# Program-order pinning of the output-projection weight splits and of the residual accumulations

A Trainium2 kernel in Tile, reviewed for correctness before it was run.

## The reference

~~~python
import math
import jax, jax.numpy as jnp
from jax import lax
import numpy as np
D_MODEL = 1024
BATCH = 1
SEQ = 1024
DEPTH = 1
CHUNK = 64
HEAD_DIM = 64
N_HEADS_A = 8
N_HEADS_B = 8
WIDTH_A = N_HEADS_A * HEAD_DIM
WIDTH_B = N_HEADS_B * HEAD_DIM
LEFT_CHUNKS = 8
BAND = (LEFT_CHUNKS + 1) * CHUNK
REL_CLIP = 256
N_REL = 2 * REL_CLIP + 1
SB_BLOCK = 128
D_FF = -(-8 * D_MODEL // (3 * 256)) * 256
IN_COLS = 3 * WIDTH_A + 3 * WIDTH_B + 2 * D_MODEL
DEEPNORM_ALPHA = (2 * DEPTH) ** 0.25
DEEPNORM_BETA = (8 * DEPTH) ** -0.25
LN_EPS = 1e-5
kernel_name = "hybrid_chunk_relbias_stickbreaking_deepnorm"
def layer_norm(x, g, b):
    xf = x.astype(jnp.float32)
    mu = jnp.mean(xf, axis=-1, keepdims=True)
    var = jnp.mean(jnp.square(xf - mu), axis=-1, keepdims=True)
    y = (xf - mu) * lax.rsqrt(var + LN_EPS) * g.astype(jnp.float32) + b.astype(jnp.float32)
    return y.astype(x.dtype)
def chunk_band_attention(q, k, v, rel_bias):
    B, S, H, dh = q.shape
    nc = S // CHUNK
    qc = q.reshape(B, nc, CHUNK, H, dh)
    pad = ((0, 0), (LEFT_CHUNKS * CHUNK, 0), (0, 0), (0, 0))
    kp = jnp.pad(k, pad).reshape(B, nc + LEFT_CHUNKS, CHUNK, H, dh)
    vp = jnp.pad(v, pad).reshape(B, nc + LEFT_CHUNKS, CHUNK, H, dh)
    kb = jnp.concatenate([kp[:, j:j + nc] for j in range(LEFT_CHUNKS + 1)], axis=2)
    vb = jnp.concatenate([vp[:, j:j + nc] for j in range(LEFT_CHUNKS + 1)], axis=2)
    scores = jnp.einsum('bcqhd,bckhd->bhcqk', qc, kb).astype(jnp.float32) / math.sqrt(dh)
    i = jnp.arange(CHUNK)[:, None]
    p = jnp.arange(BAND)[None, :]
    dist = LEFT_CHUNKS * CHUNK + i - p
    idx = jnp.clip(dist, -REL_CLIP, REL_CLIP) + REL_CLIP
    bias = rel_bias.astype(jnp.float32)[:, idx]
    valid = (jnp.arange(nc)[:, None] + jnp.arange(BAND)[None, :] // CHUNK - LEFT_CHUNKS) >= 0
    scores = scores + bias[None, :, None, :, :]
    scores = jnp.where(valid[None, None, :, None, :], scores, -jnp.inf)
    probs = jax.nn.softmax(scores, axis=-1).astype(v.dtype)
    out = jnp.einsum('bhcqk,bckhd->bcqhd', probs, vb)
    return out.reshape(B, S, H * dh)
def stick_breaking_attention(q, k, v):
    B, S, H, dh = q.shape
    nb = S // SB_BLOCK
    scale = 1.0 / math.sqrt(dh)
    qb = q.reshape(B, nb, SB_BLOCK, H, dh).transpose(1, 0, 2, 3, 4)
    key_pos = jnp.arange(S)
    def one_block(args):
        q_blk, blk = args
        z = jnp.einsum('bqhd,bshd->bhqs', q_blk, k).astype(jnp.float32) * scale
        t = blk * SB_BLOCK + jnp.arange(SB_BLOCK)
        causal = (key_pos[None, :] < t[:, None])[None, None]
        log_keep = jnp.where(causal, jax.nn.log_sigmoid(-z), 0.0)
        suffix = lax.cumsum(log_keep, axis=3, reverse=True) - log_keep
        log_w = jnp.where(causal, jax.nn.log_sigmoid(z) + suffix, -jnp.inf)
        w = jnp.exp(log_w).astype(v.dtype)
        return jnp.einsum('bhqs,bshd->bqhd', w, v)
    out = lax.map(one_block, (qb, jnp.arange(nb)))
    return out.transpose(1, 0, 2, 3, 4).reshape(B, S, H * dh)
def setup_inputs(seed: int = 0) -> dict:
    key = jax.random.key(seed)
    ks = jax.random.split(key, 16)
    D = D_MODEL
    x = jax.random.normal(ks[0], (BATCH, SEQ, D), jnp.float32)
    w_in = jax.random.normal(ks[1], (DEPTH, D, IN_COLS), jnp.float32) * D ** -0.5
    col_scale = jnp.concatenate([
        jnp.ones((2 * WIDTH_A,)), jnp.full((WIDTH_A,), DEEPNORM_BETA),
        jnp.ones((2 * WIDTH_B,)), jnp.full((WIDTH_B,), DEEPNORM_BETA),
        jnp.ones((2 * D,))]).astype(jnp.float32)
    w_in = w_in * col_scale
    b_gate = 0.01 * jax.random.normal(ks[2], (DEPTH, 2 * D), jnp.float32)
    rel_bias = 0.1 * jax.random.normal(ks[3], (DEPTH, N_HEADS_A, N_REL), jnp.float32)
    w_proj_a = jax.random.normal(ks[4], (DEPTH, WIDTH_A, D), jnp.float32) * WIDTH_A ** -0.5
    w_proj_b = jax.random.normal(ks[5], (DEPTH, WIDTH_B, D), jnp.float32) * WIDTH_B ** -0.5
    w_out = jax.random.normal(ks[6], (DEPTH, D, D), jnp.float32) * (D ** -0.5 * DEEPNORM_BETA)
    ln1_g = 1.0 + 0.02 * jax.random.normal(ks[7], (DEPTH, D), jnp.float32)
    ln1_b = 0.02 * jax.random.normal(ks[8], (DEPTH, D), jnp.float32)
    w_ffn_in = jax.random.normal(ks[9], (DEPTH, D, 2 * D_FF), jnp.float32) * D ** -0.5
    w_ffn_out = jax.random.normal(ks[10], (DEPTH, D_FF, D), jnp.float32) * (D_FF ** -0.5 * DEEPNORM_BETA)
    ln2_g = 1.0 + 0.02 * jax.random.normal(ks[11], (DEPTH, D), jnp.float32)
    ln2_b = 0.02 * jax.random.normal(ks[12], (DEPTH, D), jnp.float32)
    return {"x": x, "w_in": w_in, "b_gate": b_gate, "rel_bias": rel_bias,
            "w_proj_a": w_proj_a, "w_proj_b": w_proj_b, "w_out": w_out,
            "ln1_g": ln1_g, "ln1_b": ln1_b, "w_ffn_in": w_ffn_in,
            "w_ffn_out": w_ffn_out, "ln2_g": ln2_g, "ln2_b": ln2_b}
def reference(x, w_in, b_gate, rel_bias, w_proj_a, w_proj_b, w_out,
              ln1_g, ln1_b, w_ffn_in, w_ffn_out, ln2_g, ln2_b):
    B, S, D = x.shape
    split_pts = np.cumsum([WIDTH_A, WIDTH_A, WIDTH_A, WIDTH_B, WIDTH_B, WIDTH_B, D]).tolist()
    for l in range(DEPTH):
        h = x @ w_in[l]
        qa, ka, va, qb, kb, vb, ga, gb = jnp.split(h, split_pts, axis=-1)
        heads_a = lambda t: t.reshape(B, S, N_HEADS_A, HEAD_DIM)
        heads_b = lambda t: t.reshape(B, S, N_HEADS_B, HEAD_DIM)
        y_a = chunk_band_attention(heads_a(qa), heads_a(ka), heads_a(va), rel_bias[l]) @ w_proj_a[l]
        y_b = stick_breaking_attention(heads_b(qb), heads_b(kb), heads_b(vb)) @ w_proj_b[l]
        gate_a = jax.nn.sigmoid(ga + b_gate[l, :D])
        gate_b = jax.nn.sigmoid(gb + b_gate[l, D:])
        mix = (gate_a * y_a + gate_b * y_b) @ w_out[l]
        x = layer_norm(DEEPNORM_ALPHA * x + mix, ln1_g[l], ln1_b[l])
        gu = x @ w_ffn_in[l]
        g, u = jnp.split(gu, 2, axis=-1)
        ffn = (jax.nn.silu(g) * u) @ w_ffn_out[l]
        x = layer_norm(DEEPNORM_ALPHA * x + ffn, ln2_g[l], ln2_b[l])
    return x
_drawn_inputs = setup_inputs
def setup_inputs(seed=0):
    import zlib
    import numpy as np
    out = dict(_drawn_inputs(seed))
    spreads = {}
    factors = {'b_gate': 64.0,
     'rel_bias': 8.0,
     'w_proj_a': 3.309,
     'ln1_g': 2.749,
     'ln1_b': 2.86,
     'ln2_g': 7.991,
     'ln2_b': 8.159}
    for name, (base, spread) in spreads.items():
        noise = np.random.default_rng([zlib.crc32(name.encode()), seed]).standard_normal(out[name].shape)
        drawn = base * np.exp(spread * noise) if base else spread * noise
        out[name] = __import__('jax').numpy.asarray(drawn.astype(out[name].dtype))
    for name, factor in factors.items():
        out[name] = (out[name] * factor).astype(out[name].dtype)
    return out
~~~

## The kernel before

This version passed the check below.

Parts that the change does not touch are left out, as marked.

~~~python
from contextlib import ExitStack
import numpy as np
import concourse.bacc as _bacc
import concourse.bass as bass
import concourse.tile as tile
from concourse import bass_utils, mybir
from concourse.masks import make_identity
from concourse._compat import with_exitstack
F32 = mybir.dt.float32
F32R = mybir.dt.float32r
AF = mybir.ActivationFunctionType
ALU = mybir.AluOpType
PSUM = bass.MemoryType.PSUM
DRAM = bass.MemoryType.DRAM
P = 128
S = 1024
D = 1024
KT = D // P
DH = 64
N_PAIR = 4
N_REL = 513
D_FF = 2816
NF = D_FF // P
ALPHA = 2.0 ** 0.25
EPS = 1e-5
BIG = 1e30
HW = 512
LO, HI = slice(0, HW), slice(HW, 2 * HW)
LAG = 2
LEAD = ((6, 8, 9, 9, 10, 10, 11, 11, 12, 12, 13, 13), (7, 8, 9, 9, 10, 10, 11, 11, 12, 12, 13, 14))
FILL = (18, 18, 18, 18, 18, 18, 18, 34, 40, 40, 39, 39, 40, 38, 38, 38)
AHEAD = 8
SLOTS = dict(bw=9, pt=4, yt=3, qs=2, kh=2, kl=2, v=2, gt=3, kp=4, op=8, xt=16)
BANKS = dict(mm=2, sc=2, tr=3, pv=1)
@with_exitstack
def hybrid_trunk_kernel(ctx: ExitStack, tc, x, xt, w_first, w_v, w_in, b_gate, rel_bias, w_proj,
                        w_out, ln1_g, ln1_b, w_ffn_in, w_ffn_out, ln2_g, ln2_b, out):
    nc = tc.nc
    cst = ctx.enter_context(tc.tile_pool(name="cst", bufs=1))
    sml = ctx.enter_context(tc.tile_pool(name="sml", bufs=4))
    ps = ctx.enter_context(tc.tile_pool(name="ps", bufs=1, space=PSUM))
    dr = ctx.enter_context(tc.tile_pool(name="dr", bufs=1, space=DRAM))
    pool = ctx.enter_context(tc.tile_pool(name="slots", bufs=1))
    def slot(tag, name, dtype=F32):
        return pool.tile([P, 1024], dtype, tag=tag, name=name, bufs=SLOTS[tag])
# ... lines 46 to 49 left out
    QKV = ("qs", "kh", "kl", "v")
    def bank(tag, name):
        return ps.tile([P, HW], F32, tag=tag, name=name, bufs=BANKS[tag])
    def dram(name, n):
        return [dr.tile([P, 1024], F32, name=f"{name}{i}") for i in range(n)]
# ... lines 55 to 57 left out
    ident = cst.tile([P, P], F32, name="ident")
    make_identity(nc, ident)
    neghalf = cst.tile([P, 1], F32, name="neghalf")
    nc.gpsimd.memset(neghalf, -0.5)
    bg = cst.tile([P, 16], F32, name="bg")
    q_dr = [dr.tile([2 * P, S], F32, name=f"q_dr{i}") for i in range(8)]
    k_dr = [dr.tile([2 * P, S], F32, name=f"k_dr{i}") for i in range(8)]
    v_dr = [dr.tile([P, 8192], F32, name=f"v_dr{i}") for i in range(2)]
# ... lines 66 to 70 left out
    SEVEN = [(f0, f0 + 2) for f0 in (2, 6, 10, 14)]
    ORDER = (1, 2, 6, 5, 7, 3, 4)
    s_dr = [[dram(f"s_dr{g}_{hf}_", 7) for hf in range(2)] for g in range(4)]
    rel_dr = dr.tile([8, 896], F32, name="rel_dr")
# ... lines 75 to 85 left out
    def prep_left(W, nm, src, tag="op", raw="gt"):
        L = W["L"] = slot(raw, f"wL{nm}")
# ... lines 88 to 99 left out
    def right_sums_b(W, nm, tag):
        sub = ALU.subtract
        L, R = W["L"], W["R"]
# ... lines 103 to 131 left out
    def pair_steps(nm, W, ops, c, done, xtag="mm"):
        st = {}
        def begin(key, tag, p):
            st[key] = bank(tag, f"{key}{nm}")
            product(st[key], W, ops, p, True)
        def add(dst, src):
            added[:] = [nc.vector.tensor_tensor(dst, src, dst, ALU.add)]
        def p1():
            begin("sx", xtag, 1)
            nc.scalar.copy(c("11"), st["sx"])
        def p2():
            begin("sy", "sc", 2)
            add(c("11"), st["sy"])
            done("11", None)
        def p6():
# ... lines 147 to 151 left out
        def p7():
            product(st["sx"], W, ops, 7, False)
            add(c("22"), st["sx"])
            done("22", None)
        def p3():
            product(st["sz"], W, ops, 3, False)
            add(c("12"), st["sz"])
            done("12", None)
        def p4():
# ... lines 161 to 167 left out
    V_AT = 5
    work.insert(V_AT, ("v",))
    N_GATE, N_SQUASHED = 5, 4
# ... lines 171 to 188 left out
    warm = cst.tile([P, 256], F32, name="warm")
    nc.vector.memset(warm, 0.0)
    warm_ps = bank("mm", "warm")
    for _ in range(4):
        mm(warm_ps[:, 0:256], warm[:, 0:P], warm, start=True, stop=True)
    xh, xl = [], []
    for k in range(KT):
# ... lines 196 to 204 left out
    def in_order(instructions):
        for ins in instructions:
            tc.keep_in_program_order(ins)
    for j in range(4):
        dma(w0raw[j // 2][:, (LO, HI)[j % 2]], w_first[j])
# ... lines 210 to 219 left out
    def s_sums(kt):
        a_lo, a_hi, b_lo, b_hi = (x_part(k, cs) for k in (kt, kt + 4) for cs in (LO, HI))
        s24 = slot("kp", f"s24_{kt}")
        put = nc.vector.tensor_tensor
        put(b_hi, a_hi, b_hi, ALU.add)
        put(s24[:, LO], b_hi, a_lo, ALU.subtract)
        put(s24[:, HI], b_lo, s24[:, LO], ALU.subtract)
# ... lines 227 to 248 left out
    def project_plain(i):
# ... lines 250 to 265 left out
        def take():
            for side, (scale, d) in enumerate(((-0.125, q_dr), (1.0, k_dr))):
                h = cycle(("qs", "kl"), f"hi{side}_{i}", F32R)
                t = cycle(("qs", "kl"), f"lo{side}_{i}")
                for half in (LO, HI):
                    acc = accs[side, half.start]
                    nc.scalar.activation(h[:, half], acc, AF.Copy, scale=scale)
                    nc.vector.scalar_tensor_tensor(t[:, half], acc, scale,
                                                   h[:, half].bitcast(F32),
                                                   ALU.mult, ALU.subtract)
                store_hl(d[pair], h, t)
        return take
    def project(i):
# ... lines 279 to 286 left out
        def out_qk(side):
            scale = (-0.125 if pair < 4 else 0.125) if side == "1" else 1.0
            t = tl[side]
            h = cycle(QKV, f"hi{side}_{i}", F32R)
            nc.scalar.activation(h, t, AF.Copy, scale=scale)
            nc.vector.scalar_tensor_tensor(t, t, scale, h.bitcast(F32), ALU.mult, ALU.subtract)
            d = (q_dr, k_dr)[side == "2"]
            store_hl(d[pair], h, t)
# ... lines 295 to 320 left out
    def v_prepare(p):
        put, sub = nc.vector.tensor_tensor, ALU.subtract
        v_ops[p] = []
        for h in range(2):
            X, U, Z, Y = (v_src[n][h] for n in range(4))
# ... lines 326 to 338 left out
    def v_steps():
# ... lines 340 to 352 left out
        def step(p, following):
            accs = by if p in (2, 5, 3) else bx
            first = p in (1, 2, 5)
            def run():
# ... lines 357 to 362 left out
                for h in range(2):
                    for j in range(4):
                        for i in range(2):
# ... lines 366 to 368 left out
                            for n, (a, b) in enumerate(((xh_, wh), (xh_, wl), (xl_, wh))):
                                mm(accs[j], a, b, start=(first and kt == n == 0),
                                   stop=(kt == 3 and n == 2), skip_group_check=True)
                for j in range(4):
                    acc = spread(accs[j])
# ... lines 374 to 380 left out
                    else:
                        nc.vector.tensor_tensor(raw, acc, raw, ALU.add)
                        done(name, j, raw)
            return run
# ... lines 385 to 419 left out
    def begin_w(srcs, name, raw, hl, lo_eng, in_turn=False):
        r = raw(f"wr_{name}")
        srcs = srcs if isinstance(srcs, list) else [(slice(0, 1024), srcs)]
        for cs, src in srcs:
            ins = dma(r[:, cs], src)
            if in_turn:
                tc.keep_in_program_order(ins)
        def end(tied=False):
            hi = hl(f"wh_{name}", F32R)
            lo = hl(f"wl_{name}", F32R)
            for ins in (nc.scalar.copy(hi, r),
                        lo_eng.tensor_tensor(lo, r, hi.bitcast(F32), ALU.subtract)):
                if tied:
                    tc.keep_in_program_order(ins)
            return hi, lo
        return end
# ... lines 436 to 439 left out
    def sum_wo(j):
        put, sub = nc.vector.tensor_tensor, ALU.subtract
        x_, y_, z_, u_ = (cycle(QKV, f"wo{n}r{j}") for n in ("11", "12", "21", "22"))
        for t, n in ((x_, "11"), (y_, "12"), (u_, "22"), (z_, "21")):
            dma(t, wo_src[n][j])
# ... lines 445 to 546 left out
    def scores(name, hd, b, c0, n):
        q = hd["qs"][:, b * P:(b + 1) * P]
        ksl = slice(b * P + c0, b * P + c0 + n)
        sc = bank("sc", name)
        mm(sc[:, 0:n], q, hd["kh"][:, ksl], start=True, stop=False)
        mm(sc[:, 0:n], q, hd["kl"][:, ksl], start=False, stop=True)
        return sc
    def weight_tiles(nm, g):
# ... lines 555 to 558 left out
    def rel_bias_tile(hd):
# ... lines 560 to 562 left out
        dma(braw[:, 0:640],
            bass.AP(tensor=src.tensor, offset=src.offset, ap=[[1, P], [1, 640]]))
        def end(tied=True):
            bias = hd["bias"] = slot("kp", f"bias{head}")
            ins = nc.scalar.activation(bias[:, 0:640], braw[:, 0:640][:, ::-1], AF.Copy, scale=-1.0)
            if tied:
                tc.keep_in_program_order(ins)
            eng = nc.vector if tied else nc.gpsimd
            eng.memset(bias[0:DH, 576:640], BIG)
# ... lines 572 to 577 left out
    def soft_block(hd, b, s):
# ... lines 579 to 581 left out
        st = sml.tile([P, 4], F32, name=f"st_{nm}", tag="st", bufs=8)
        cuts = [(0, 320), (320, 320)] if w == 640 else [(0, w)]
        for i, (c0, n) in enumerate(cuts):
            sc = scores(f"sc_{nm}_{i}", hd, b, c0, n)
            nc.vector.tensor_tensor_reduce(
                out=s[:, c0:c0 + n], in0=sc[:, 0:n], in1=bias[:, c0:c0 + n],
                op0=ALU.add, op1=ALU.min, scale=1.0,
                scalar=(3.0e38 if i == 0 else st[:, 0:1]), accum_out=st[:, i:i + 1])
        flush_soft()
        m = len(cuts) - 1
        nc.scalar.activation(s[:, 0:w], s[:, 0:w], AF.Exp, bias=st[:, m:m + 1],
                             scale=-1.0, accum_out=st[:, 2:3])
        def divide():
            nc.vector.reciprocal(st[:, 3:4], st[:, 2:3])
            nc.gpsimd.tensor_scalar(s[:, 0:w], s[:, 0:w], st[:, 3:4], 0.0, ALU.mult, ALU.add)
        undivided.append(divide)
    aside = []
# ... lines 599 to 604 left out
    def stick_block(hd, b, be):
# ... lines 606 to 612 left out
        for c0, n in cuts:
            sc = scores(f"sc_{nm}_{c0}", hd, b, c0, n)
            e = c0 + n
            m0 = max(c0, 1)
            nc.scalar.activation(kp[:, c0:e], sc[:, 0:n], AF.Sigmoid, scale=-1.0)
            nc.scalar.activation(be[:, m0:e], sc[:, m0 - c0:n], AF.Sigmoid)
            if c0 == 0:
                nc.vector.tensor_tensor_scan(kp[:, 0:e], kp[:, 0:e], ident_ps()[:, 0:e], 0.0,
                                             ALU.mult, ALU.add)
            else:
                nc.vector.tensor_tensor_scan(kp[:, c0:e], kp[:, c0:e], ident_ps()[:, 0:n],
                                             kp[:, c0 - 1:c0], ALU.mult, ALU.bypass)
            nc.gpsimd.tensor_tensor(be[:, m0:e], be[:, m0:e], kp[:, m0 - 1:e - 1], ALU.mult)
    later = []
    def value_steps(hd, g, wt):
# ... lines 628 to 634 left out
        for i, kb in enumerate(kbs):
# ... lines 636 to 639 left out
            def turn(kb=kb, lo_q=lo_q, hi_q=hi_q, n=n, pts=pts):
# ... lines 641 to 646 left out
                pts.append(pt)
            def mult(i=i, kb=kb, lo_q=lo_q, n=n, pts=pts):
                v = hd["v"]
                if i == 0:
# ... lines 651 to 656 left out
                if last:
# ... lines 658 to 660 left out
                    if hd["i"] == 7:
                        nc.scalar.copy(yt[r, gs], pv[0][DH:P])
                        nc.vector.tensor_tensor(yt[r, gs], pv[0][0:DH], yt[r, gs], ALU.add)
                        if h == 1:
                            if g == 0:
                                yh[7], yl[7] = (slot("xt", f"y{p}7", F32R) for p in "hl")
                            split(yh[7][:, gs], yl[7][:, gs], yt[:, gs])
                    else:
# ... lines 669 to 673 left out
                        dma(other[r, gs], both[(DH, 0)[h]:(P, DH)[h], gs])
                        def add():
                            nc.gpsimd.tensor_tensor(yt[r, gs], yt[r, gs], yv[r, gs], ALU.add)
                            if h == 1 and g == 1:
                                if hd["i"] > 4:
                                    for n, cs in ((6, LO), (8, HI)):
                                        later.append([n, lambda cs=cs: split_y(hd["i"], yt, cs)])
                                else:
                                    dma(y_dr[hd["i"]], yt)
                        later.append([3 + hd["br"], add])
            steps.append((turn, mult))
        return steps
    def fill_all():
        w = first_w
        got = []
        for i in range(first_gate, 15):
            end = begin_gate(i + 1, nc.gpsimd)
            yield from gate(i, w, lambda: got.append(end(True)))
            w = got.pop()
        end = begin_proj(0, 0)
        ends = {}
        pieces = []
        def freed(k):
            if k < 4:
                ends[k] = begin_y(k)
            if 1 < k < 6:
                ends[k - 2](LO)
                pieces.append(lambda: ends[k - 2](HI))
            elif k > 5:
                pieces.pop(0)()
        yield from gate(15, w, lambda: None, freed)
        w = end()
        gates = {0: begin_gA(0)}
        for cc in range(4):
            if cc < 3:
                end = begin_proj(0, cc + 1)
            for j in range(2):
                c = 2 * cc + j
                t = gates.pop(c)
                squash(t, c, 0)
                if c < 7:
                    gates[c + 1] = begin_gA(c + 1)
                for hf, cs in enumerate((LO, HI)):
                    acc = bank("mm", f"yAps{c}_{hf}")
                    if j == 1 and hf == 0 and cc < 3:
                        got.append(end())
                    for k in range(4):
                        ks = slice(j * HW + k * P, j * HW + (k + 1) * P)
                        for n, (lw, rx) in enumerate(((w[0], yh), (w[0], yl), (w[1], yh))):
                            mm(acc, lw[:, ks], rx[k][:, cs], start=(k == n == 0),
                               stop=(k == 3 and n == 2))
                            yield 1.0
                        if k == 1 and pieces:
                            pieces.pop(0)()
                    nc.vector.tensor_tensor(t[:, cs], acc, t[:, cs], ALU.mult)
                if c < KEEP:
                    dma(m_dr[c], t)
                else:
                    kept[c] = t
                if c == 0:
                    end_y = begin_y(4)
                elif c < 3:
                    end_y((LO, HI)[c - 1])
            if cc < 3:
                w = got.pop()
    def begin_proj(br, cc):
        hl = [slot("op", f"wy{p}{br}_{cc}", F32R) for p in "hl"]
        for d, t in zip(wp_dr[4 * br + cc], hl):
            dma(t.bitcast(F32), d)
        return lambda: hl
    def begin_gA(c):
        t = slot("gt", f"gA{c}")
        dma(t, g_dr[2 * c])
        return t
    KEEP, kept = 5, {}
    yh, yl = [None] * 8, [None] * 8
    def begin_y(i):
        raw = slot("op", f"yraw{i}")
        dma(raw, y_dr[i])
        return lambda cs: split_y(i, raw, cs)
    def split_y(i, raw, cs):
        if yh[i] is None:
            yh[i] = slot("xt", f"yh{i}", F32R)
            yl[i] = slot("xt", f"yl{i}", F32R)
        hi, lo = yh[i][:, cs], yl[i][:, cs]
        tc.keep_in_program_order(nc.scalar.copy(hi, raw[:, cs]))
        tc.keep_in_program_order(
            nc.gpsimd.tensor_tensor(lo, raw[:, cs], hi.bitcast(F32), ALU.subtract))
    def squash(t, c, br):
        col = br * 8 + c
        if c >= N_SQUASHED:
            tc.keep_in_program_order(
                nc.scalar.activation(t, t, AF.Sigmoid, bias=bg[:, col:col + 1]))
    fill = fill_all()
    state = dict(t=0.0, done=False)
    def fill_until(t):
        while state["t"] < t and not state["done"]:
            try:
                state["t"] += next(fill)
            except StopIteration:
                state["done"] = True
    heads = []
    for i in range(8):
        ytile = []
        def yt_of(i=i, ytile=ytile):
            if not ytile:
                ytile.append(slot("yt", f"yt{i}"))
            return ytile[0]
        for h in range(2):
            heads.append(dict(br=i // 4, h=h, n=(i % 4) * 2 + h, yt=yt_of, i=i))
    wunits, vsteps = [], []
    for hd in heads:
        for g in range(2):
            box = []
            for j in range(4):
                def unit(hd=hd, g=g, j=j, box=box):
                    if j == 0:
                        box.extend(weight_tiles(f"{'ab'[hd['br']]}{hd['n']}_{g}", g))
                    (soft_block, stick_block)[hd["br"]](hd, 4 * g + j, box[j])
                wunits.append(unit)
            for st in range(8 - 4 * g):
                vsteps.append((hd, g, st, box))
    wo = {}
    def begin_wo(name, raws, tag):
        ends = [begin_w((wt_dr if name in wt_dr else wo_src)[name][j], f"o{name}_{j}", of(raw),
                        of(tag), nc.vector, True) for j, raw in enumerate(raws)]
        def end():
            wo[name] = [end_j() for end_j in ends]
        return end
    def wo_op(name, kt):
        cs = (LO, HI)[kt % 2]
        return tuple(t[:, cs] for t in wo[name][kt // 2])
    wi = 0
    pend = []
    steps_of = {}
    nhead = 12
    goal = 0.0
    for hd in heads[:2]:
        load_qk(hd)
    heads[0]["end_bias"](False)
    load_v(heads[0])
    for si, (hd, g, st, box) in enumerate(vsteps):
        hidx, pos = si // nhead, si % nhead
        if hidx < 14 and pos == 8:
            load_qk(heads[hidx + 2])
            if hidx < 6:
                later.append([3, heads[hidx + 2]["end_bias"]])
        if pos == 4:
            if hidx < 15:
                load_v(heads[hidx + 1])
            else:
                next_w = begin_proj(1, 3)()
                end_11, end_21 = (begin_wo(name, raws, "xt")
                                  for name, raws in (("11", ("qs", "kh")), ("21", ("kl", "v"))))
        if hidx == 15 and pos == 10:
            end_11()
        early = hd["br"] == 0 and st == LAG - 1 and len(pend) == LAG
        if early and g == 1:
            pend.pop(0)()
        while wi < min(hidx * 8 + LEAD[hd["br"]][pos], len(wunits)):
            wunits[wi]()
            wi += 1
        if si == 0:
            goal += AHEAD
            heads[1]["end_bias"](False)
            fill_until(goal)
        if st == 0:
            steps_of[(hidx, g)] = value_steps(hd, g, box)
        turn, mult = steps_of[(hidx, g)][st]
        for item in list(later):
            item[0] -= 1
            if item[0] == 0:
                later.remove(item)
                item[1]()
        turn()
        last = goal
        goal += FILL[hidx] / nhead
        fill_until(0.5 * (last + goal))
        if early and g == 0:
            pend.pop(0)()
        pend.append(mult)
        wait = hd["br"] == 0 and st == LAG
        while len(pend) > LAG + wait:
            pend.pop(0)()
        fill_until(goal)
    for m_ in pend:
        m_()
    fill_until(1e9)
    m_high = [None] * 8
    raw_22 = slot("pt", "m22")
    m_first = [slot(tag, f"m1_{kt}", F32R) for kt, tag in enumerate(("yt", "yt", "yt", "pt"))]
    m_ab = [[None] * 4 for _ in range(2)]
    acc_t = []
    def quarter(q):
        return slice(q * 2 * P, (q + 1) * 2 * P)
    def m_sums(kt, a, b):
        put, sub = nc.vector.tensor_tensor, ALU.subtract
        g, (q0, q1, q2, q3) = m_first[kt], (quarter(q) for q in range(4))
        split(g[:, q2], g[:, q3], b[:, q0])
        nc.scalar.copy(raw_22[:, quarter(kt)], b[:, q1])
        put(b[:, q1], a[:, q1], b[:, q1], ALU.add)
        put(a[:, q1], a[:, q0], a[:, q1], sub)
        put(a[:, q0], b[:, q1], a[:, q0], sub)
        put(b[:, q0], b[:, q0], a[:, q0], sub)
        for n, t in enumerate((a, b)):
            o = m_ab[n][kt] = slot("bw", f"m{'ab'[n]}_{kt}", F32R)
            split(o[:, LO], o[:, HI], t[:, LO])
    def more_acc(tag):
        tt = len(acc_t)
        acc_t.append(slot(tag, f"acc{tt}"))
        dma(acc_t[tt], x[tt * P:(tt + 1) * P, :])
    def m_op(p, kt):
        if p in (1, 2):
            q = 0 if p == 1 else 2
            return m_first[kt][:, quarter(q)], m_first[kt][:, quarter(q + 1)]
        if p == 4:
            return tuple(t[:, quarter(kt)] for t in ops_22)
        o, q = {6: (m_ab[0], 0), 7: (m_ab[0], 1), 3: (m_ab[1], 0), 5: (m_ab[1], 1)}[p]
        return o[kt][:, quarter(q)], o[kt][:, quarter(q + 2)]
    m_raw = {}
    def high(c):
        t = m_high[c] = cycle(QKV, f"mo{c}", F32R)
        split(t[:, LO], t[:, HI], m_raw[c][:, HI])
    for n, c in enumerate((6, 7, 5, 4, 2, 3, 1, 0)):
# ... lines 898 to 909 left out
        for hf, cs in enumerate((LO, HI)):
            acc = bank(("sc", "mm")[hf], f"yBps{c}_{hf}")
            mm3(acc, [(w[0][:, ks], w[1][:, ks], yh[4 + k][:, cs], yl[4 + k][:, cs])
                      for k, ks in ((k, slice((c % 2) * HW + k * P, (c % 2) * HW + (k + 1) * P))
                                    for k in range(4))])
            nc.vector.tensor_tensor(gB[:, cs], acc, gB[:, cs], ALU.mult)
            nc.vector.tensor_tensor(mA[:, cs], gB[:, cs], mA[:, cs], ALU.add)
        m_raw[c] = mA
        if c < 4:
# ... lines 919 to 939 left out
    def layer_norm(t, g, b, name, quick, done=lambda cs: None, n_st=2):
        st = sml.tile([P, 24], F32, name=f"bn_{name}", tag="bn")
        mv = sml.tile([P, 3], F32, name=f"mv_{name}", tag="mv")
# ... lines 943 to 945 left out
        nc.vector.bn_aggr(mv[:, 0:2], st[:, 0:6 * n_st])
        nc.vector.tensor_scalar(mv[:, 2:3], mv[:, 1:2], EPS, None, ALU.add)
        nc.gpsimd.tensor_tensor(mv[:, 2:3], mv[:, 2:3], neghalf, ALU.pow)
        nc.vector.scalar_tensor_tensor(t, t, mv[:, 0:1], g, ALU.subtract, ALU.mult)
        if quick:
            for cs in (LO, HI):
                nc.vector.scalar_tensor_tensor(t[:, cs], t[:, cs], mv[:, 2:3], b[:, cs],
                                               ALU.mult, ALU.add)
                done(cs)
        else:
            nc.scalar.activation(t, t, AF.Copy, scale=mv[:, 2:3])
            nc.gpsimd.tensor_tensor(t, t, b, ALU.add)
            done(slice(0, D))
    ops_1 = {p: [] for p in range(1, 8)}
    x1raw, x1low, ops_21 = [], [], []
    def x1_operands(hf, acc_t):
        for kt in range(4):
            tps = []
            for k in (kt, kt + 4):
                tp = bank("tr", f"x1ps{hf}_{k}")
                for j in range(4):
                    ins = tr(tp[:, j * P:(j + 1) * P],
                             acc_t[4 * hf + j][:, k * P:(k + 1) * P], ident)
                    if j == k == 0:
                        tc.keep_in_program_order(ins)
                tps.append(tp)
            if hf == 0:
# ... lines 973 to 986 left out
                x1low.append(low)
        if hf == 0:
            return
        put, sub = nc.vector.tensor_tensor, ALU.subtract
        def split_two(src, pa, pb, tags, kt):
            h = cycle(tags, f"x1S{pa}{pb}h_{kt}", F32R)
            l = cycle(tags, f"x1S{pa}{pb}l_{kt}", F32R)
            split(h, l, src)
            ops_1[pa].append((h[:, LO], l[:, LO]))
            ops_1[pb].append((h[:, HI], l[:, HI]))
        for kt in range(4):
            raw, low = x1raw[kt], x1low[kt]
            put(low[:, HI], low[:, LO], low[:, HI], ALU.add)
            put(low[:, LO], raw[:, LO], low[:, LO], sub)
            put(raw[:, LO], low[:, HI], raw[:, LO], sub)
            put(raw[:, HI], raw[:, HI], raw[:, LO], sub)
            split_two(raw, 6, 3, ("xt",), kt)
        for kt in range(4):
            split_two(x1low[kt], 7, 5, QKV, kt)
    g1 = bcast(ln1_g, slot("kp", "ln1g"))
    b1 = bcast(ln1_b, slot("kp", "ln1b"))
    Wf = [dict() for _ in range(NF)]
    def left_f(f):
        prep_left(Wf[f], f"f{f}", w_ffn_in[f], "bw" if f == 2 else "op")
    def right_f(f):
        prep_right(Wf[f], f"f{f}", w_ffn_in[NF + f], "bw")
        if f > 1:
            prep_last(Wf[f], f"f{f}", "op")
    def plain_half(half, x1, between=lambda: None):
        accs = []
        for key, tag in (("hl", "mm"), ("hr", "sc")):
            accs.append(bank(tag, f"plain{key}_{half.start}f"))
            wh, wl = Wf[0][key]
            mm3(accs[-1], [(wh[:, k * P:(k + 1) * P], wl[:, k * P:(k + 1) * P], *x1[k])
                           for k in (0, 4, 1, 5, 2, 6, 3, 7)])
            if key == "hl":
                between()
        gt0, h0 = first_h
        nc.scalar.activation(gt0[:, half], accs[0], AF.Silu)
        nc.vector.tensor_tensor(h0[:, half], accs[1], gt0[:, half], ALU.mult)
    def plain_rest():
        plain_half(HI, ops_21 + ops_1[4])
        dma(h_dr[0], first_h[1])
    def up_steps(f):
        tl = {}
        def c(name):
            if name == "12":
                if "h" not in tl:
                    tl["h"] = cycle(("yt", "yt", "yt", "bw"), f"h{f}")
                return tl["h"][:, LO]
            if "t" not in tl:
                tl["t"] = slot(("yt", "yt", "bw")[f] if f < 3 else "kp", f"gt{f}")
            return tl["t"][:, LO if name == "11" else HI]
        def done(name, acc):
            if name == "11":
                nc.scalar.activation(c("11"), c("11"), AF.Silu)
            elif name == "12":
                nc.vector.tensor_tensor(c("12"), c("12"), c("11"), ALU.mult)
            elif name == "21":
                h = tl["h"]
                nc.scalar.activation(h[:, HI], acc, AF.Silu)
                nc.vector.tensor_tensor(h[:, HI], h[:, HI], c("22"), ALU.mult)
                if f in pair_of:
                    h_tiles[f] = h
                    if f % 2:
                        pieces.extend(left_sums(f - 1))
                else:
                    dma(h_dr[f], h)
        return pair_steps(f"f{f}", Wf[f], ops_1, c, done, "pv" if f == 2 else "mm")
    pair_of = {f + d: (g, i) for g, fs in enumerate(SEVEN) for i, f in enumerate(fs)
               for d in range(2)}
    h_tiles, pieces = {}, []
    def left_sums(f):
        g, i = pair_of[f]
        a, b = h_tiles.pop(f), h_tiles.pop(f + 1)
        def out(p, src):
            def piece():
                o = slot("op", f"sl{f}_{p}", F32R)
                o4 = o.rearrange("p (t k c) -> p t k c", t=2, k=2)
                split(o4[:, :, 0, :], o4[:, :, 1, :], src.rearrange("p (t c) -> p t c", t=2))
                for hf, cs in enumerate((LO, HI)):
                    dma(s_dr[g][hf][ORDER.index(p)][:, i * HW:(i + 1) * HW],
                        o[:, cs].bitcast(F32))
            return piece
        def put(dst, in0, in1, op):
            return lambda: nc.vector.tensor_tensor(dst, in0, in1, op)
        a_lo, a_hi, b_lo, b_hi = a[:, LO], a[:, HI], b[:, LO], b[:, HI]
        return [out(1, a_lo), out(4, b_hi),
                put(b_hi, a_hi, b_hi, ALU.add), put(a_hi, a_lo, a_hi, ALU.subtract),
                out(5, b_hi), put(a_lo, b_hi, a_lo, ALU.subtract), out(2, b_lo),
                out(7, a_hi), put(b_lo, b_lo, a_lo, ALU.subtract), out(6, a_lo), out(3, b_lo)]
    def next_piece(i):
        if pieces:
            pieces.pop(0)()
    def take_in(tt, cs, acc, scale=ALPHA):
        nc.vector.scalar_tensor_tensor(acc_t[tt][:, cs], acc_t[tt][:, cs], scale, acc,
                                       ALU.mult, ALU.add)
    def norm_1(tt, quick):
        layer_norm(acc_t[tt], g1, b1, f"1_{tt}", quick)
        dma(x1_dr[tt], acc_t[tt])
    bx, by = {}, {}
    for p in (1, 2, 6, 5, 3, 7, 4):
        first = p in (1, 2, 5)
        name = {1: "11", 2: "21", 3: "22", 4: "t4", 5: "t1", 6: "t2", 7: "t3"}[p]
        t0, cs, scale = {1: (0, LO, ALPHA), 2: (0, LO, 1.0), 6: (0, HI, ALPHA), 5: (2, HI, ALPHA),
                         3: (0, HI, 1.0), 7: (2, HI, 1.0), 4: (2, LO, ALPHA)}[p]
        for j in range(2):
            accs = by if p in (2, 5, 3) else bx
            if first:
                accs[j] = bank({1: "mm", 2: "sc", 5: "tr"}[p], f"ops{p}_{j}")
            for kt in range(4):
                lh, ll = (t[:, j * P:(j + 1) * P] for t in m_op(p, kt))
                wh, wl = wo_op(name, kt)
                for n, (a, b) in enumerate(((lh, wh), (lh, wl), (ll, wh))):
                    mm(accs[j], a, b, start=(first and kt == n == 0), stop=(kt == 3 and n == 2),
                       skip_group_check=True)
            take_in(t0 + j, cs, accs[j], scale)
            if p in (3, 4):
                norm_1(t0 + j, False)
        if p == 1:
            high(last_c)
            end_t1()
            end_t3 = begin_wo("t3", ("gt", "bw"), "op")
        elif p == 2:
            end_22()
            end_t4 = begin_wo("t4", ("gt", "gt"), "op")
            ops_22 = [slot("yt", f"m22{q}", F32R) for q in "hl"]
            split(*ops_22, raw_22)
            for _ in range(2):
                more_acc("pt")
        elif p == 6:
            end_t3()
        elif p == 5:
            end_t4()
        elif p == 3:
            for tag in ("yt", "yt", "yt", "bw"):
                more_acc(tag)
            end_12 = begin_wo("12", ("gt", "gt"), "xt")
    left_f(0)
    R0 = slot("gt", "wRf0")
    dma(R0, w_ffn_in[NF])
    Wf[0]["hr"] = split_w(R0, "wrf0", "bw")
    left_f(1)
    right_f(1)
    for hf, cs in enumerate((LO, HI)):
        for tt in range(4, 8):
            acc = bank(("mm", "sc")[hf], f"ops{tt}_{hf}")
            o = (tt - 4) * P
            pairs = []
            for blk in range(2):
                for kt in range(4):
                    t = m_high[(kt + 4, kt)[blk]]
                    pairs.append((t[:, o:o + P], t[:, HW + o:HW + o + P],
                                  *wo_op(f"{blk + 1}{hf + 1}", kt)))
            mm3(acc, pairs)
            take_in(tt, cs, acc)
            if hf == 0 and tt == 5:
                end_12()
            if hf == 1:
                norm_1(tt, tt > 5)
                if tt == 4:
                    x1_operands(0, acc_t)
        if hf == 0:
            left_f(2)
    first_h = []
    def second_half():
        x1_operands(1, acc_t)
        first_h.extend(slot("yt", n) for n in ("gt0", "h0"))
    plain_half(LO, ops_1[1] + ops_1[2], second_half)
    prep_last(Wf[1], "f1", "op")
    run_pairs([up_steps(f) for f in range(1, NF)], lambda i: left_f(i + 1) if i > 1 else None,
              lambda i: right_f(i + 1), first=2, aside=next_piece, then=plain_rest)
    acc_t = [slot("op", f"x1_{tt}") for tt in range(8)]
    def load_plain(f0, f1, tags):
        hs = []
        take = lambda name, dtype: cycle(tags, name, dtype)
        for f in range(f0, f1):
            hs.append(load_w(h_dr[f], f"h{f}", of("gt"), take, nc.vector) +
                      load_w(w_ffn_out[f * P:(f + 1) * P, :], f"fo{f}", of("gt"), take,
                             nc.vector))
        return hs
    def down_plain(hs, tt, evac, cuts=((0, HW), (HW, D))):
        ts_ = slice(tt * P, (tt + 1) * P)
        for n, (c0, c1) in enumerate(cuts):
            cs = slice(c0, c1)
            acc = bank(("mm", "tr", "sc")[n], f"fps{hs[0][0].name}_{tt}_{n}")[:, 0:c1 - c0]
            mm3(acc, [(hh[:, ts_], hl[:, ts_], oh[:, cs], ol[:, cs]) for hh, hl, oh, ol in hs])
            evac(acc_t[tt][:, cs], acc)
    def add_to(dst, acc):
        nc.vector.tensor_tensor(dst, acc, dst, ALU.add)
    def right_sums(g, Ws, tags):
        def take(name):
# ... lines 1179 to 1189 left out
        for f, W in zip(SEVEN[g], Ws):
            L, R = load(f, "gt", LO), load(f, "yt", HI)
# ... lines 1192 to 1212 left out
    def down_seven(g, hf, Ws, ls, between):
# ... lines 1214 to 1216 left out
        for p in ORDER:
            for j in range(2):
                tt = 2 * hf + j
                nm = f"{g}_{tt}"
                up, lo = acc_t[tt], acc_t[tt + 4]
                if p == 1:
                    bx[j] = bank(("mm", "tr")[hf], f"dx{nm}")
# ... lines 1224 to 1241 left out
    LEFT = ("bw",) * 4 + ("kp",) + ("bw",) * 5 + ("kp",) * 3
# ... lines 1243 to 1246 left out
    for tt in range(8):
        dma(acc_t[tt], x1_dr[tt])
        down_plain(first, tt, lambda dst, acc: nc.vector.scalar_tensor_tensor(
            dst, dst, ALPHA, acc, ALU.mult, ALU.add))
        for _ in range(2):
            with tc.issue_after(added[0].ins):
# ... lines 1253 to 1264 left out
    for tt in range(8):
        end = tt == 7
        down_plain(last, tt, add_to, ((0, HW), (HW, 768), (768, D)) if end else ((0, HW), (HW, D)))
        layer_norm(acc_t[tt], *norm2, f"2_{tt}", end,
                   lambda cs: dma(out[tt * P:(tt + 1) * P, cs], acc_t[tt][:, cs]),
                   4 if end else 2)
def granules(w):
# ... lines 1272 to 1292 left out
def kernel(**inputs):
# ... lines 1294 to 1296 left out
    ap = {n: nc.dram_tensor(f"in_{n}_dram", a.shape, mybir.dt.from_np(a.dtype),
                            kind="ExternalInput").ap() for n, a in arrs.items()}
    o = nc.dram_tensor("out_0_dram", (1, S, D), F32, kind="ExternalOutput").ap()
# ... lines 1300 to 1305 left out
~~~

## The change

The change stops the scheduler from moving two groups of instructions around the output projection. The hi/lo splits of every `w_out` operand, made through `begin_wo`, are now tied on ScalarE and VectorE. Each `take_in`, which adds a projection result from PSUM into `acc_t`, is tied on VectorE. The arithmetic is unchanged; the aim is a steadier instruction order between the last attention heads and the first layer norm.

~~~diff
--- before.py
+++ after.py
@@ -797,9 +797,9 @@
     def begin_wo(name, raws, tag):
         ends = [begin_w((wt_dr if name in wt_dr else wo_src)[name][j], f"o{name}_{j}", of(raw),
                         of(tag), nc.vector, True) for j, raw in enumerate(raws)]
         def end():
-            wo[name] = [end_j() for end_j in ends]
+            wo[name] = [end_j(True) for end_j in ends]
         return end
     def wo_op(name, kt):
         cs = (LO, HI)[kt % 2]
         return tuple(t[:, cs] for t in wo[name][kt // 2])
@@ -1078,10 +1078,10 @@
     def next_piece(i):
         if pieces:
             pieces.pop(0)()
     def take_in(tt, cs, acc, scale=ALPHA):
-        nc.vector.scalar_tensor_tensor(acc_t[tt][:, cs], acc_t[tt][:, cs], scale, acc,
-                                       ALU.mult, ALU.add)
+        t = acc_t[tt][:, cs]
+        tc.keep_in_program_order(nc.vector.scalar_tensor_tensor(t, t, scale, acc, ALU.mult, ALU.add))
     def norm_1(tt, quick):
         layer_norm(acc_t[tt], g1, b1, f"1_{tt}", quick)
         dma(x1_dr[tt], acc_t[tt])
     bx, by = {}, {}
~~~

## The check

The check is the build for the chip, then a run in the instruction-level simulator with its race detector on. The run must end, and the outputs must be finite and agree with the reference within bounds. The ways it can end:

A. it passes
B. a data race: two accesses to the same memory (SBUF, PSUM or DRAM) that nothing orders, a PSUM bank conflict among them
C. a semaphore race: a wait that different increments can meet, or an increment or clear that is not ordered with a wait and can change what the wait sees
D. deadlock or hang: instructions wait on each other for ever, whether the build finds the cycle, the simulator stops, or the run times out
E. NaN or inf turns up in an output or on the way
F. wrong values: finite, but they differ from the reference by more than the check allows
G. a read of memory that was never written or still holds another tile's data, or an access out of bounds
H. the build refuses the kernel: no space, an operand or instruction that the hardware rules do not allow, or a check of the builder such as low-precision accumulation
I. the chip stops the program with an error

## The review, before the run

**Values, shapes, dtypes.** `take_in` computes the same expression through a view named `t`. `end_j(True)` issues the same copy and subtraction. Operands, scales and dtypes are unchanged, so numerics, uninitialised reads and bounds stay as in the passing version.

**Races and semaphores.** Tile still derives every wait from tile accesses, and a tie only adds ordering. PSUM banks and `start`/`stop` flags are untouched.

**What a tie adds.** In `x1_operands` only one transpose per half is tied (`if j == k == 0`), among untied matmuls. That is useful only if a tied instruction is held behind untied work traced earlier on its engine. The Trainium skill's PSUM page calls the ScalarE and VectorE queues strict FIFO. A tie is therefore safe only if no earlier instruction that the tied one is held behind needs something the tied one must release.

**`end_11`, head 15, position 10.** It needs four `xt` slots, and all 16 are held by `yh`/`yl`.
- `FILL` sums to 472, and with `AHEAD` 8 the total is 480. That matches six gates of 48 matmuls plus 192 for the A projection.
- The goal here is about 473.7, so 474 matmuls are traced, 186 of them in the A projection.
- These reach k=1 of the last accumulator, so the four tiles of y0 and y1 have had their last read. The slots come from earlier work. Safe.

**`t1`, `t3`, `t4`, `22`.** `op` has 8 slots.
- `end_t3` follows product 6, which appears to free the four tiles of `t2`. `end_t4` follows product 5, which frees `t1`.
- Their raws are released by splits traced earlier.
- `22` and `12` fit `xt` beside `11` and `21`: 16 in all. Safe as far as the shown lines go.

**`take_in` during the seven products.** `acc_t[2]` and `acc_t[3]` load into `pt` after product 2. `acc_t[4]` to `acc_t[6]` take `yt` slots: one that is free, and the two that `ops_22` releases after product 4. Both come before their `take_in`. Safe.

**`end_12`, the least trusted place.** Its raws come from `begin_wo("12", ("gt", "gt"), "xt")` after product 3 and hold two of the three `gt` slots until `end_12` splits them. Between the two calls the code traces:
- `left_f(0)`: a raw in the third `gt` slot, freed by its own split;
- `R0 = slot("gt", "wRf0")`: the same slot, freed by `split_w`;
- `left_f(1)`: `L` in the same slot, kept because the right sums read `W["L"]` and `W["R"]`;
- `right_f(1)`: `R`, which would be a fourth live `gt` tile.

The body of `prep_right` is not shown. `R0` uses `gt`, and three slots suit L, R and the next L. `left_f(2)` is also postponed until after `end_12`. All of this suggests that R lives in `gt`.

R's load must then wait for a raw of `12` to be released. Before the change this was harmless: the untied split of `12` could pass the stalled instructions of `right_f(1)`.

Now the `12` copy on ScalarE stays behind the splits of `right_f(1)`, and its subtraction on VectorE stays behind the sums of `right_f(1)`. Those wait for R, R waits for a `gt` slot, and the slot waits for the `12` split. That closes a cycle.

The tied `take_in` of tile 4 is also traced after `right_f(1)`. It stalls on VectorE too, so the PSUM banks stop draining. The builder should report this as a slot deadlock.

**What would save it.** R may sit in another tag, or ties may order only tied instructions among themselves. The shown code argues against both without excluding either.

Chances: A 0.34, B 0.01, C 0.01, D 0.60, E 0.005, F 0.01, G 0.01, H 0.01, I 0.005.

Forecast: D

## The result

The version deadlocked.

~~~text
DeadlockException: Deadlock detected!
Tile wRf1_7682 (needed by I-7683, InstDMACopy from kernel.py::97) is waiting for a slot of tag 'gt' of pool 'slots' (bufs=3); all of that tag's slots are held by wLf1_7676, wr_o12_0_7586, wr_o12_1_7588.
Tile ops6_0_7758 (needed by I-7759, InstMatmult from kernel.py::82) is waiting for a slot of tag 'mm' of pool 'ps' (bufs=2); all of that tag's slots are held by ops4_0_7698, ops5_0_7724.
If the tiles on a line above must be live at the same time, raise bufs= for their tag or give some of them another tag.
  line 1300, in kernel: with tile.TileContext(nc) as tc:
~~~

## The repair

A later version passed the same check. Against the failing version:

~~~diff
--- before.py
+++ after.py
@@ -1116,38 +1116,37 @@
                 more_acc("pt")
         elif p == 6:
             end_t3()
         elif p == 5:
             end_t4()
         elif p == 3:
             for tag in ("yt", "yt", "yt", "bw"):
                 more_acc(tag)
             end_12 = begin_wo("12", ("gt", "gt"), "xt")
+    end_12()
     left_f(0)
     R0 = slot("gt", "wRf0")
     dma(R0, w_ffn_in[NF])
     Wf[0]["hr"] = split_w(R0, "wrf0", "bw")
     left_f(1)
     right_f(1)
     for hf, cs in enumerate((LO, HI)):
         for tt in range(4, 8):
             acc = bank(("mm", "sc")[hf], f"ops{tt}_{hf}")
             o = (tt - 4) * P
             pairs = []
             for blk in range(2):
                 for kt in range(4):
                     t = m_high[(kt + 4, kt)[blk]]
                     pairs.append((t[:, o:o + P], t[:, HW + o:HW + o + P],
                                   *wo_op(f"{blk + 1}{hf + 1}", kt)))
             mm3(acc, pairs)
             take_in(tt, cs, acc)
-            if hf == 0 and tt == 5:
-                end_12()
             if hf == 1:
                 norm_1(tt, tt > 5)
                 if tt == 4:
                     x1_operands(0, acc_t)
         if hf == 0:
             left_f(2)
     first_h = []
     def second_half():
         x1_operands(1, acc_t)
~~~

## Which parts matter

Each of these was run through the same check:

- only the part of the repair at lines 1125 to 1125 (from `left_f(0)`) of the failing version: deadlocked, as before

## Why

**Fault.** `end_12()` is traced too late for instructions that may no longer move. `wo[name] = [end_j(True) for end_j in ends]` pins both halves of each `12` split: the `nc.scalar.copy` and the `nc.vector` subtraction. They keep their trace position, after `right_f(1)`, while the raws they must release occupy slots that `right_f(1)` needs.

**Code order and slots.** `SLOTS` gives `gt` three slots.
1. In the `p == 3` branch, `end_12 = begin_wo("12", ("gt", "gt"), "xt")` loads two raws, the holders `wr_o12_0` and `wr_o12_1`. One slot is left.
2. `left_f(0)` and then `R0` pass through that slot, each released by its own split.
3. `left_f(1)` puts `wLf1` there. It is still held when its partner is requested, because the right sums use both `W["L"]` and `W["R"]`.
4. `right_f(1)` asks for `wRf1`, a fourth live `gt` tile. This is the waiter.
5. Tiles 4 and 5 of half 0 take banks `ops4_0` and `ops5_0`. Each is followed by a tied `take_in`.
6. Only after tile 5, at `if hf == 0 and tt == 5:`, does `end_12()` trace the last readers of the raws.

So the holders are taken before the waiter, and their release is traced after it. `wRf1` waits for a raw to be released. The tied split waits behind the earlier `right_f(1)` work on its engines. That work waits for `wRf1`. In the earlier version the untied split could be scheduled ahead, and the same slot counts passed.

**Second line of the message.** It is a consequence. `ops6_0`, tile 6 of half 0, needs one of the two `mm` banks. `ops4_0` and `ops5_0` still hold them, because their tied `take_in` stands on VectorE behind the same stalled work. The list names no other missing slot, so a missing `acc_t` tile is unlikely to explain the stall.

**Repair.** It moves `end_12()` to just before `left_f(0)`. The pinned split now precedes every FFN load in trace order, and both raws are released before `wRf1` is requested. This removes the cycle rather than hiding it: no slot count changes and both groups of ties stay. That the four `xt` tiles of `12` find room this early is shown by the pass.

**Both edits count.** Adding the early call alone still deadlocked. The old call then remains and runs `end()` a second time. It reads both raws again after `right_f(1)`, so their last reader is as late as before; it also asks for four more `xt` tiles. The message of that run is not printed, so this reading rests on the code. Removing the late call alone would leave `wo["12"]` unset when `wo_op` first asks for it in half 1 (not run).

**Not settled.**
- The body of `prep_right` and the rule of `keep_in_program_order` are not printed. The message places `wRf1` in `gt`. The stalled `take_in` suggests that a tied instruction waits for earlier untied work: no earlier tied instruction in the printed code needs `wRf1`, though the lines left out could hold one.
- The two hunks were not tried apart. By the trace above the split tie alone closes the cycle, while the `take_in` tie alone would leave the `12` split free to pass (not run).

## On a chip

The builder stops with an exception, so no program reaches a chip. If the same order were issued, it would hang: the Trainium skill's PSUM page says the ScalarE and VectorE queues are strict FIFO, and the printed code and the message together put the release of the raws behind work that needs their slot.

## The review in hindsight

The review was right, on the mechanism as well as the letter. The deciding step was to list every `gt` tile alive between `begin_wo("12", ("gt", "gt"), "xt")` and `end_12()`, and to find that `R` "would be a fourth live `gt` tile" against three slots. It then asked what the tie took away: "the untied split of `12` could pass the stalled instructions of `right_f(1)`".

It also read the strength of a tie from existing use, where `x1_operands` ties one transpose among untied matmuls. It foresaw the second line of the message too, in "It stalls on VectorE too, so the PSUM banks stop draining."

The tag of `R` lies in lines left out above. The review inferred it from `R0 = slot("gt", "wRf0")` among other signs, and named it as one of two open points; the tool message then confirmed the tag.

## What to carry to other kernels

When a change pins instructions to program order, look at each pinned instruction that is the last reader of a pooled tile. Count the live tiles of that tag between the tile's load and that reader. If the code asks for more than `bufs` live tiles in between, check whether work that the pinned instruction must now follow waits for the extra tile. If it does, the earlier version depended on reordering, and the pin turns that into a slot deadlock. When moving such a reader earlier, remove the old call as well: adding the early call alone still deadlocked here.
